# A change to a kernel

A Trainium2 kernel in Tile. Each change is traced through the code before it is run; then its result is given, and at the end why.

## The inputs

From the reference program:

~~~python
D_MODEL = 1024
BATCH = 1
SEQ = 1024
DEPTH = 2
HEAD_DIM = 64
N_A_LAYERS = DEPTH // 2
N_B_LAYERS = DEPTH - N_A_LAYERS
MAIN_W = (3 * D_MODEL) // 4
DIFF_HEADS = MAIN_W // (2 * HEAD_DIM)
DIFF_W = DIFF_HEADS * 2 * HEAD_DIM
SB_HEADS = MAIN_W // HEAD_DIM
SB_W = SB_HEADS * HEAD_DIM
MEM_HEADS = 4
MEM_LEN = 256
MEM_W = D_MODEL - MAIN_W
MEM_HEAD_DIM = MEM_W // MEM_HEADS
MIX_W = DIFF_W + MEM_W
A_IN = 3 * DIFF_W + MEM_W + MIX_W
B_IN = SB_W + MEM_W + MIX_W
ROPE_DIM = HEAD_DIM // 4
ROPE_THETA = 500000.0
BLOCK = 128
EPS = 1e-6
kernel_name = "yoco_diffattn_stickbreak_memory_hybrid"
_drawn_inputs = setup_inputs
def setup_inputs(seed: int = 0) -> dict:
    key = jax.random.key(seed)
    ks = jax.random.split(key, 24)
    nrm = lambda k, shape: jax.random.normal(k, shape, jnp.float32)
    gain = lambda k, shape: 1.0 + 0.02 * nrm(k, shape)
    s_in = D_MODEL ** -0.5
    return {
        "x": nrm(ks[0], (BATCH, SEQ, D_MODEL)),
        "mem": nrm(ks[1], (BATCH, MEM_LEN, D_MODEL)),
        "positions": jnp.broadcast_to(jnp.arange(SEQ, dtype=jnp.int32), (BATCH, SEQ)),
        "a_norm": gain(ks[2], (N_A_LAYERS, D_MODEL)),
        "a_w_in": nrm(ks[3], (N_A_LAYERS, D_MODEL, A_IN)) * s_in,
        "a_q_norm": gain(ks[4], (N_A_LAYERS, HEAD_DIM)),
        "a_k_norm": gain(ks[5], (N_A_LAYERS, HEAD_DIM)),
        "a_lambda_q1": 0.1 * nrm(ks[6], (N_A_LAYERS, HEAD_DIM)),
        "a_lambda_k1": 0.1 * nrm(ks[7], (N_A_LAYERS, HEAD_DIM)),
        "a_lambda_q2": 0.1 * nrm(ks[8], (N_A_LAYERS, HEAD_DIM)),
        "a_lambda_k2": 0.1 * nrm(ks[9], (N_A_LAYERS, HEAD_DIM)),
        "a_subln": gain(ks[10], (N_A_LAYERS, 2 * HEAD_DIM)),
        "a_w_out": nrm(ks[11], (N_A_LAYERS, MIX_W, D_MODEL)) * (MIX_W ** -0.5),
        "kv_norm": gain(ks[12], (D_MODEL,)),
        "w_kv_shared": nrm(ks[13], (D_MODEL, 2 * SB_W)) * s_in,
        "b_norm": gain(ks[14], (N_B_LAYERS, D_MODEL)),
        "b_w_in": nrm(ks[15], (N_B_LAYERS, D_MODEL, B_IN)) * s_in,
        "b_w_out": nrm(ks[16], (N_B_LAYERS, MIX_W, D_MODEL)) * (MIX_W ** -0.5),
        "mem_norm": gain(ks[17], (DEPTH, D_MODEL)),
        "mem_w_kv": nrm(ks[18], (DEPTH, D_MODEL, 2 * MEM_W)) * s_in,
        "mem_q_norm": gain(ks[19], (DEPTH, MEM_HEAD_DIM)),
        "mem_k_norm": gain(ks[20], (DEPTH, MEM_HEAD_DIM)),
    }
def setup_inputs(seed=0):
    import zlib
    import numpy as np
    out = dict(_drawn_inputs(seed))
    spreads = {}
    factors = {'a_norm': 3.328,
     'a_q_norm': 7.348,
     'a_k_norm': 6.316,
     'a_lambda_q1': 5.236,
     'a_lambda_k2': 8.0,
     'a_subln': 6.139,
     'kv_norm': 8.0,
     'b_norm': 8.0,
     'mem_norm': 8.0,
     'mem_q_norm': 8.0,
     'mem_k_norm': 8.0}
    for name, (base, spread) in spreads.items():
        noise = np.random.default_rng([zlib.crc32(name.encode()), seed]).standard_normal(out[name].shape)
        drawn = base * np.exp(spread * noise) if base else spread * noise
        out[name] = __import__('jax').numpy.asarray(drawn.astype(out[name].dtype))
    for name, factor in factors.items():
        out[name] = (out[name] * factor).astype(out[name].dtype)
    return out
~~~

## The kernel

This version passes the check below. Parts that the changes do not touch are left out, as marked.

~~~python
from contextlib import ExitStack
import concourse.bass as bass
import concourse.tile as tile
from concourse import mybir
from concourse._compat import with_exitstack
from concourse.masks import make_identity
F32 = mybir.dt.float32
F32R = mybir.dt.float32r
BF16 = mybir.dt.bfloat16
AF = mybir.ActivationFunctionType
ALU = mybir.AluOpType
AX = mybir.AxisListType
PSUM = bass.MemoryType.PSUM
EPS = 1e-6
LAMBDA_INIT = 0.2
NEG = -1e30
HP = 150
NH = 6
TWO_PI = 6.283185307179586476925286766559
GA, GKV, GB, GM, GS = 0, 8, 16, 24, 40
def _parts(value, bits, n):
    import math
    out = []
    for _ in range(n):
        m, e = math.frexp(value)
        q = math.ldexp(math.floor(m * 2 ** bits), e - bits)
        out.append(q)
        value -= q
        if value <= 0.0:
            break
    return out
@with_exitstack
def trunk(ctx: ExitStack, tc: tile.TileContext, xT, memT, pos, gains, vecs, wA, wAm, wAg, wAo,
          wB, wBm, wBg, wBo, wM, invf, out):
    nc = tc.nc
    P = 128
    V, S, G, T = nc.vector, nc.scalar, nc.gpsimd, nc.tensor
    cst = ctx.enter_context(tc.tile_pool(name="cst", bufs=1))
    hp = ctx.enter_context(tc.tile_pool(name="hp", bufs=2))
    wp = ctx.enter_context(tc.tile_pool(name="wp", bufs=11))
    rawp = ctx.enter_context(tc.tile_pool(name="rawp", bufs=4))
    kp = ctx.enter_context(tc.tile_pool(name="kp", bufs=3))
    vp = ctx.enter_context(tc.tile_pool(name="vp", bufs=3))
    qp = ctx.enter_context(tc.tile_pool(name="qp", bufs=6))
    ep = ctx.enter_context(tc.tile_pool(name="ep", bufs=4))
    wtp = ctx.enter_context(tc.tile_pool(name="wtp", bufs=2))
    wk = ctx.enter_context(tc.tile_pool(name="wk", bufs=2))
    sm = ctx.enter_context(tc.tile_pool(name="sm", bufs=4))
    slp = ctx.enter_context(tc.tile_pool(name="slp", bufs=5))
    drp = ctx.enter_context(tc.tile_pool(name="drp", bufs=1, space=bass.MemoryType.DRAM))
    psc = ctx.enter_context(tc.tile_pool(name="psc", bufs=3, space=PSUM))
    ppj = ctx.enter_context(tc.tile_pool(name="ppj", bufs=2, space=PSUM))
    ptr = ctx.enter_context(tc.tile_pool(name="ptr", bufs=3, space=PSUM))
    y_dr = [drp.tile([2, 8, P, 512], F32, name=f"y_dr{l}") for l in range(2)]
    kv_dr = drp.tile([P, 2, 512], F32, name="kv_dr")
    x1_dr = drp.tile([2, P, 8, 512], F32, name="x1_dr")
    identF = cst.tile([P, P], F32, name="identF")
    make_identity(nc, identF)
    identR = cst.tile([P, P], F32R, name="identR")
    V.tensor_copy(identR, identF)
    maskA = cst.tile([P, 512], BF16, name="maskA")
    V.memset(maskA, 0.0)
    G.affine_select(out=maskA[:, 384:], in_=maskA[:, 384:], pattern=[[-1, P]], compare_op=ALU.is_ge, fill=NEG,
                    base=0, channel_multiplier=1)
    onesD = cst.tile([P, 1], F32, name="onesD")
    V.memset(onesD, 1.0 / 1024.0)
    onesV = cst.tile([P, 1], F32, name="onesV")
    V.memset(onesV, 1.0 / 128.0)
    mhalf = cst.tile([P, 8], F32, name="mhalf")
    V.memset(mhalf, -0.5)
    gn = cst.tile([P, 41], F32, name="gn")
    nc.scalar.dma_start(gn, gains)
    vb = cst.tile([P, 6, 64], F32, name="vb")
    nc.scalar.dma_start(vb, vecs[0:6].partition_broadcast(P))
    V.tensor_scalar(vb[:, 0:6:2, :], vb[:, 0:6:2, :], 0.125, None, ALU.mult)
    pos_i = cst.tile([P, 8], mybir.dt.int32, name="pos_i")
    nc.scalar.dma_start(pos_i, pos)
    def tt(eng, out_, a, b, op):
        eng.tensor_tensor(out_, a, b, op)
    def urgent(off=HP):
        return tc.high_priority(offset=off)
    def rsqrt_pool(t, n):
        with urgent():
            G.tensor_tensor(t, t, mhalf[:, :n], ALU.pow)
    def load_w(src, n, gcols=(), way="pool"):
        raw = rawp.tile([P, 384], F32, name="raw", tag="raw")
        nc.sync.dma_start(raw[:, :n], src)
        w = wp.tile([P, 2, 384], F32R, name="w", tag="w")
        if way == "vector" and gcols:
            for a, b, g in gcols:
                S.activation(w[:, 0, a:b], raw[:, a:b], AF.Copy, scale=g)
                V.scalar_tensor_tensor(w[:, 1, a:b], raw[:, a:b], g, w[:, 0, a:b].bitcast(F32),
                                       ALU.mult, ALU.subtract)
# ... lines 94 to 101 left out
        return w
    def load_packed(src, gbase=None, way="pool"):
        ws = []
        flat = src.rearrange("p k m -> p (k m)")
        for i, k0 in enumerate((0, 3, 6)):
            n = min(3, 8 - k0)
            gc = ()
            if gbase is not None:
                gc = [(j * P, (j + 1) * P, gn[:, gbase + k0 + j:gbase + k0 + j + 1]) for j in range(n)]
            ws.append(load_w(flat[:, k0 * P:(k0 + n) * P], n * P, gc, way))
        return lambda part, kt: ws[kt // 3][:, part, (kt % 3) * P:(kt % 3 + 1) * P]
    r_t = [cst.tile([P, 8], F32, name=f"r_t{l}") for l in range(2)]
    er_t = [cst.tile([P, 8], F32, name=f"er_t{l}") for l in range(2)]
    rb = cst.tile([P, 1024], F32, name="rb")
    def squares(a, x, first):
        if first:
            S.activation(a[:, 0, :], x, AF.Square)
        else:
            S.activation(a[:, 1, :], x, AF.Square)
            tt(V, a[:, 0, :], a[:, 0, :], a[:, 1, :], ALU.add)
    def load_x(src, c, gbase, l, hs, pool, m, st=None):
        st = {} if st is None else st
        def piece(i):
            if i == 0:
                hs[c] = hp.tile([P, 2, 8, 512], F32R, name="h", tag="h")
                if l == 0:
                    st["a"] = ep.tile([P, 2, 512], F32, name="accs", tag="e")
            h = hs[c]
            xs = pool.tile([P, m, 512], F32, name="xs", tag="wT" if pool is wtp else "e")
            nc.sync.dma_start(xs, src[:, m * i:m * i + m, :])
            for j in range(m):
                kt = m * i + j
                if l == 0:
                    squares(st["a"], xs[:, j, :], kt == 0)
                if gbase is None:
                    S.copy(h[:, 0, kt, :], xs[:, j, :])
                    tt(V, h[:, 1, kt, :], xs[:, j, :], h[:, 0, kt, :].bitcast(F32), ALU.subtract)
                else:
                    g = gn[:, gbase + kt:gbase + kt + 1]
                    S.activation(h[:, 0, kt, :], xs[:, j, :], AF.Copy, scale=g)
                    V.scalar_tensor_tensor(h[:, 1, kt, :], xs[:, j, :], g, h[:, 0, kt, :].bitcast(F32),
                                           ALU.mult, ALU.subtract)
        r = r_t[l][:, 4 * c:4 * c + 4]
        def norms():
            ms = ptr.tile([P, 512], F32, name="ms", tag="tr")
            for b in range(4):
                T.matmul(ms[:, b:b + 1], st["a"][:, 0, b * P:(b + 1) * P], onesD, start=True, stop=True)
            V.tensor_scalar(r, ms[:, :4], EPS, None, ALU.add)
            V.tensor_scalar(er_t[l][:, 4 * c:4 * c + 4], r, EPS, None, ALU.mult)
            rsqrt_pool(r, 4)
        def rows():
            t = ptr.tile([P, 512], F32, name="rows", tag="tr")
            for b in range(4):
                T.matmul(t[:, b * P:(b + 1) * P], r[:, b:b + 1].broadcast_to([P, P]), identF,
                         start=True, stop=True)
            S.copy(rb[:, c * 512:(c + 1) * 512], t)
        return [(0, lambda i=i: piece(i)) for i in range(8 // m)], [(40, norms), (880, rows)]
    rope = cst.tile([P, 2, 8, 2, 16], F32, name="rope", tag="tab")
    cg, sg = rope[:, 0], rope[:, 1]
    keep = {}
    def stick_mask():
        m = keep["m"] = cst.tile([P, 1024], BF16, name="stick", tag="tab")
        V.memset(m, 0.0)
        G.affine_select(out=m[:, 896:], in_=m[:, 896:], pattern=[[-1, P]], compare_op=ALU.is_gt, fill=1.0,
                        base=0, channel_multiplier=1)
    def rope_tables():
        tab = ep.tile([P, 12, 64], F32, name="tab", tag="e")
# ... lines 169 to 174 left out
        MAGIC = 12582912.0
        big = TWO_PI * 4096.0
        V.tensor_scalar(m, ang, 1.0 / big, MAGIC, ALU.mult, ALU.add)
        V.tensor_scalar(m, m, MAGIC, None, ALU.subtract)
        for c in _parts(big, 7, 8):
            V.scalar_tensor_tensor(ang, m, -c, ang, ALU.mult, ALU.add)
        V.tensor_scalar(n, ang, 1.0 / TWO_PI, MAGIC, ALU.mult, ALU.add)
        V.tensor_scalar(n, n, MAGIC, None, ALU.subtract)
        for c in _parts(TWO_PI, 11, 4):
            V.scalar_tensor_tensor(ang, n, -c, ang, ALU.mult, ALU.add)
        pi = 3.1415925
        V.tensor_scalar(ang, ang, pi, -pi, ALU.min, ALU.max)
        S.activation(ra, ang, AF.Abs)
        hpi = tab[:, 8, :1]
        V.memset(hpi, TWO_PI / 4.0)
        S.activation(sn, ang, AF.Sin)
        S.activation(cs, ra, AF.Sin, scale=-1.0, bias=hpi)
        sn3 = sn.rearrange("p (b f) -> p b f", f=8)
        cs3 = cs.rearrange("p (b f) -> p b f", f=8)
        nsn = tab[:, 9, :]
        V.tensor_scalar(nsn, sn, -1.0, None, ALU.mult)
        nsn3 = nsn.rearrange("p (b f) -> p b f", f=8)
        for qk in range(2):
            gv = vb[:, qk, :]
            for half in range(2):
                sl = slice(half * 8, half * 8 + 8)
                so = slice(8 - half * 8, 16 - half * 8)
                tt(V, cg[:, :, qk, sl], cs3, gv[:, sl].unsqueeze(1).broadcast_to([P, 8, 8]), ALU.mult)
                tt(V, sg[:, :, qk, sl], nsn3 if half == 0 else sn3,
                   gv[:, so].unsqueeze(1).broadcast_to([P, 8, 8]), ALU.mult)
    nlam = cst.tile([P, 1], F32, name="nlam")
    def lambdas():
        lv = ep.tile([P, 6, 64], F32, name="lv", tag="e")
        nc.scalar.dma_start(lv[:, 0:4, :], vecs[6:10].partition_broadcast(P))
        t = lv[:, 4:6, :]
        d = sm.tile([P, 2], F32, name="ld", tag="ld", bufs=1)
        for i in range(2):
            tt(V, t[:, i, :], lv[:, 2 * i, :], lv[:, 2 * i + 1, :], ALU.mult)
        V.tensor_reduce(d, t, AX.X, ALU.add)
        S.activation(d, d, AF.Exp)
        tt(V, nlam, d[:, 1:2], d[:, 0:1], ALU.subtract)
        V.tensor_scalar(nlam, nlam, LAMBDA_INIT, None, ALU.subtract)
    def new_nat():
        return wk.tile([P, 10, 64], F32R, name="nat", tag="nat", bufs=3)
    def head_rs(ps, ng, er):
        sq = wk.tile([P, 256], F32, name="sq", tag="sq")
        S.activation(sq[:, :ng * 64], ps[:, :ng * 64], AF.Square, scale=0.125)
        ss = sm.tile([P, 4], F32, name="ss", tag="ss")
        V.tensor_reduce(ss[:, :ng], sq[:, :ng * 64].rearrange("p (g d) -> p g d", d=64), AX.X, ALU.add)
        V.tensor_scalar(ss[:, :ng], ss[:, :ng], er, None, ALU.add)
        rsqrt_pool(ss[:, :ng], ng)
        return ss
    def split_qk(A4, scale=None):
        nat = new_nat()
        kd = A4[:, 1, :, :].unsqueeze(2).broadcast_to([P, 2, 2, 64])
        kh = nat[:, 4:8, :].rearrange("p (c e) d -> p c e d", c=2)
        if scale is None:
            S.copy(nat[:, 0:4:3, :], A4[:, 0, :, :])
            S.copy(kh, kd)
        else:
            S.activation(nat[:, 0:4:3, :], A4[:, 0, :, :], AF.Copy, scale=scale)
            S.activation(kh, kd, AF.Copy, scale=scale)
        for i, (lo, hi) in enumerate(((1, 0), (8, 4))):
            o, a, h = nat[:, lo:lo + 2, :], A4[:, i, :, :], nat[:, hi:hi + 4:3, :].bitcast(F32)
            if scale is None:
                tt(G, o, a, h, ALU.subtract)
            else:
                V.scalar_tensor_tensor(o, a, scale, h, ALU.mult, ALU.subtract)
        return nat
    C512, C384, C256 = 648, 489, 327
    def mixed(main, fill):
        r = []
        tm, tf = sum(c for c, _ in main) or 1, sum(c for c, _ in fill) or 1
        i = j = 0
        dm = df = 0.0
        while i < len(main) or j < len(fill):
            if j >= len(fill) or (i < len(main) and dm / tm <= df / tf):
                r.append(main[i])
                i, dm = i + 1, dm + main[i][0]
            else:
                r.append(fill[j])
                j, df = j + 1, df + fill[j][0]
        return r
    def merge(main, fill):
        for _, f in mixed(main, fill):
            f()
    def mm3(o, a, b, first, last):
        T.matmul(o, a[0], b[0], start=first, stop=False)
        T.matmul(o, a[0], b[1], start=False, stop=False)
        T.matmul(o, a[1], b[0], start=False, stop=last)
    def P_chunks(u, b, hs):
        st = {}
        def go(kt):
            if kt == 0:
                st["ps"] = ppj.tile([P, 512], F32, name="pq", tag="pj")
            h, tok, w = hs[b // 4], slice((b % 4) * P, (b % 4 + 1) * P), u.ws[kt]
            mm3(st["ps"][:, :u.n], (h[:, 0, kt, tok], h[:, 1, kt, tok]), (w[:, 0, :u.n], w[:, 1, :u.n]),
                kt == 0, kt == 7)
            if kt == 7:
                u.evac(b, st["ps"])
        c = C384 if u.n == 384 else C256
        return [(c, lambda kt=kt: go(kt)) for kt in range(8)]
    def first_P(u, hs):
        st = []
        def go(kt):
            if kt == 0:
                st.extend(psc.tile([P, 512], F32, name="pq0", tag="sc") for _ in range(3))
                st.append(ptr.tile([P, 512], F32, name="pq0", tag="tr"))
            for b in range(4):
                h, tok, w = hs[0], slice(b * P, (b + 1) * P), u.ws[kt]
                mm3(st[b][:, :u.n], (h[:, 0, kt, tok], h[:, 1, kt, tok]), (w[:, 0, :u.n], w[:, 1, :u.n]),
                    kt == 0, kt == 7)
        def ev(b):
            u.evac(b, st[b])
        return [(4 * C384, lambda kt=kt: go(kt)) for kt in range(8)], [(0, lambda b=b: ev(b)) for b in range(4)]
    silu = {}
    def gate_chunks(l, t, wf, hs, c):
        st = {}
        def go(kt):
            if kt == 0:
                st["ps"] = ppj.tile([P, 512], F32, name="pg", tag="pj")
            f, h, ps = wf[t], hs[c], st["ps"]
            mm3(ps, (f(0, kt), f(1, kt)), (h[:, 0, kt, :], h[:, 1, kt, :]), kt == 0, kt == 7)
            if kt < 7:
                return
            tok = slice(c * 512, c * 512 + 512)
            sl = silu[(l, t, c)] = slp.tile([P, 512], F32, name="sl", tag="sl")
            if l == 0:
                tt(V, sl, ps, rb[:, tok], ALU.mult)
                S.activation(ps, sl, AF.Abs)
                S.activation(ps, ps, AF.Tanh, scale=0.5)
                for o in (0, 256):
                    e = wk.tile([P, 256], F32, name="ge", tag="tmp")
                    G.tensor_scalar(e, sl[:, o:o + 256], 0.0, None, ALU.min)
                    S.activation(e, e, AF.Exp)
                    V.scalar_tensor_tensor(e, ps[:, o:o + 256], 1.0, e, ALU.add, ALU.mult)
                    V.scalar_tensor_tensor(sl[:, o:o + 256], e, 0.5, sl[:, o:o + 256], ALU.mult, ALU.mult)
            else:
                tt(V, sl, ps, rb[:, tok], ALU.mult)
                S.activation(ps, sl, AF.Sigmoid)
                tt(V, sl, sl, ps, ALU.mult)
        return [(C512, lambda kt=kt: go(kt)) for kt in range(8)]
    def silu_cols(l, t, c):
        return silu[(l, t, c // 2)][:, c % 2 * 256:c % 2 * 256 + 256]
    def T_chunks(u, b):
        def keys():
            nat = u.nat[b]
            t = ptr.tile([P, 512], F32, name="ta", tag="tr")
            for i in range(3):
                T.transpose(t.bitcast(F32R)[:, i * P:(i + 1) * P], nat[:, 4 + 2 * i:6 + 2 * i, :], identR)
            o = (b % 4) * P
            with urgent():
                S.copy(u.k[b // 4][:, :, o:o + P], t[:, :384].rearrange("p (g t) -> p g t", g=3))
        def queries():
            nat = u.nat.pop(b)
            t = ptr.tile([P, 512], F32, name="tb", tag="tr")
            for i in range(2):
                T.transpose(t.bitcast(F32R)[:, i * P:(i + 1) * P], nat[:, 2 * i:2 * i + 2, :], identR)
            q = qp.tile([P, 2, P], F32R, name="q", tag="q")
            with urgent():
                S.copy(q, t[:, :256].rearrange("p (g t) -> p g t", g=2))
            u.q[b] = q
        return [(400, keys), (400, queries)]
    def pieces_of(b):
        L = (b + 1) * P
        return [(o, min(512, L - o)) for o in range(0, L, 512)]
    def scores(u, c, b, i):
        o, n = pieces_of(b)[i]
        rows = slice(64 * c, 64 * c + 64)
        q, k = u.q[b], u.k[i]
        sc = psc.tile([P, 512], F32, name="sc", tag="sc")
        m = max(n, 256)
        T.matmul(sc[:, :m], q[:, c, :], k[:, c, :m], start=True, stop=False)
        T.matmul(sc[:, :m], q[rows, c, :], k[rows, 2, :m], start=False, stop=True)
        return sc[:, :n]
    def scores_cost(n):
        return 2 * 0.4245 * max(n, 256) + 30
    def to_wT(w, nk, wT, qo, k0=0):
        t = ptr.tile([P, 512], F32, name="tw", tag="tr")
        for j in range(nk):
            T.transpose(t[:, j * P:(j + 1) * P], w[:, j * P:(j + 1) * P], identF)
        t3 = t[:, :nk * P].rearrange("p (k q) -> p k q", k=nk)
        hi = wT[:, 0, k0:k0 + nk, qo:qo + P]
        with urgent():
            S.copy(hi, t3)
            tt(V, wT[:, 1, k0:k0 + nk, qo:qo + P], t3, hi.bitcast(F32), ALU.subtract)
    def new_wT(n):
        return [wtp.tile([P, 2, 4, 256], F32R, name="wT", tag="wT") for _ in range(n)]
    def causal_wT(u, b, key):
        cc = b // 2
        ng = (2 * cc + 2 + 3) // 4
        def go(g):
            if b % 2 == 0 and g == 0:
                u.wT = new_wT(ng)
                k = 2 * cc + 1
                G.memset(u.wT[k // 4][:, :, k % 4, 0:P].bitcast(F32), 0.0)
            n = min(4, b + 1 - 4 * g)
            to_wT(u.w[key][:, g * 512:g * 512 + n * P], n, u.wT[g], (b % 2) * P)
            if g == (b + 4) // 4 - 1:
                u.w.pop(key)
        return [(109 * min(4, b + 1 - 4 * g), lambda g=g: go(g)) for g in range((b + 4) // 4)]
    def store_y(l, t, c, y):
        nc.sync.dma_start(y_dr[l][c // 2, t, :, (c % 2) * 256:(c % 2) * 256 + 256], y)
    splits = {}
    def y_split(l, c):
        if (l, c) not in splits:
            splits[(l, c)] = hp.tile([P, 2, 8, 512], F32R, name="yh", tag="h")
        return splits[(l, c)]
    def halves(l, t, c, P0, P1):
        tmp = wk.tile([P, 256], F32, name="tmp", tag="tmp")
        y = wk.tile([P, 256], F32, name="y", tag="y")
        S.copy(tmp[0:64, :], P0[64:128, :])
        S.copy(tmp[64:128, :], P1[0:64, :])
        tt(V, y[0:64, :], P0[0:64, :], tmp[0:64, :], ALU.add)
        tt(V, y[64:128, :], P1[64:128, :], tmp[64:128, :], ALU.add)
        tt(G, y, y, silu_cols(l, t, c), ALU.mult)
        yh = y_split(l, c // 2)
        o = slice(c % 2 * 256, c % 2 * 256 + 256)
        S.copy(yh[:, 0, t, o], y)
        tt(G, yh[:, 1, t, o], y, yh[:, 0, t, o].bitcast(F32), ALU.subtract)
    rmem = cst.tile([P, 2], F32, name="rmem")
    ermem = cst.tile([P, 2], F32, name="ermem")
    class MemUnit:
        n = 256
        def __init__(self, l):
            self.l = l
            self.nat, self.q, self.w = {}, {}, {}
        def kv_products(self, banks):
            l = self.l
            st = {}
            def go(kt):
                if kt == 0:
                    pool, tag = banks
                    st["ps"] = [pool.tile([P, 512], F32, name="pm", tag=tag) for _ in range(2)]
                    if l == 0:
                        st["acc"] = wk.tile([P, 256], F32, name="accm", tag="y")
                x = rawp.tile([P, 384], F32, name="raw", tag="raw")[:, :256]
                nc.sync.dma_start(x, memT[:, kt, :])
                g = gn[:, GM + 8 * l + kt:GM + 8 * l + kt + 1]
                hm = wp.tile([P, 2, 384], F32R, name="hm", tag="w")
                S.activation(hm[:, 0, :256], x, AF.Copy, scale=g)
                V.scalar_tensor_tensor(hm[:, 1, :256], x, g, hm[:, 0, :256].bitcast(F32),
                                       ALU.mult, ALU.subtract)
                if l == 0:
                    acc = st["acc"]
                    S.activation(acc if kt == 0 else x, x, AF.Square)
                    if kt:
                        tt(V, acc, acc, x, ALU.add)
                ws = [load_w(wM[l, :, kt, 256 * i:256 * i + 256], 256, way="vector") for i in range(2)]
                for mb in range(2):
                    tok = slice(mb * P, mb * P + P)
                    for i in range(2):
                        mm3(st["ps"][mb][:, 256 * i:256 * i + 256], (hm[:, 0, tok], hm[:, 1, tok]),
                            (ws[i][:, 0, :256], ws[i][:, 1, :256]),
                            kt == 0 and i == 0, kt == 7 and i == 1)
            def take():
                if l == 0:
                    ms = ptr.tile([P, 512], F32, name="ms", tag="tr")
                    for b in range(2):
                        T.matmul(ms[:, b:b + 1], st["acc"][:, b * P:(b + 1) * P], onesD, start=True, stop=True)
                    V.tensor_scalar(rmem, ms[:, :2], EPS, None, ALU.add)
                    V.tensor_scalar(ermem, rmem, EPS, None, ALU.mult)
                    rsqrt_pool(rmem, 2)
                self.kv = []
                for mb in range(2):
                    raw = slp.tile([P, 512], F32, name="kvp", tag="sl")
# ... lines 441 to 445 left out
        def kv_chunks(self):
            l = self.l
            st = {}
            def stats():
                self.km = kp.tile([P, 6, 256], F32R, name="km", tag="k")
                self.vm = vp.tile([P, 2, 4, 2, 64], F32R, name="vm", tag="v")
                st["nat"] = []
                for mb in range(2):
                    ps = self.kv[mb]
                    if l == 1:
                        ps = slp.tile([P, 512], F32, name="kvm", tag="sl")
# ... lines 457 to 462 left out
                    v3 = ps[:, 256:512].rearrange("p (g d) -> p g d", d=64)
                    S.activation(self.vm[:, mb, :, 0, :], v3, AF.Copy, scale=r)
                    V.scalar_tensor_tensor(self.vm[:, mb, :, 1, :], v3, r, self.vm[:, mb, :, 0, :].bitcast(F32),
                                           ALU.mult, ALU.subtract)
                    st["nat"].append(A3)
            def prep(mb, i):
                A3 = st["nat"][mb][:, 2 * i:2 * i + 2, :]
                nat = st["t", mb, i] = new_nat()
                S.copy(nat[:, 0:4, :].rearrange("p (h e) d -> p h e d", e=2),
                       A3.unsqueeze(2).broadcast_to([P, 2, 2, 64]))
                tt(V, nat[:, 4:6, :], A3, nat[:, 0:4:2, :].bitcast(F32), ALU.subtract)
            def turn(mb, i):
                nat = st["t", mb, i]
                ta = ptr.tile([P, 512], F32, name="ta", tag="tr")
                for h in range(3):
                    T.transpose(ta.bitcast(F32R)[:, h * P:(h + 1) * P], nat[:, 2 * h:2 * h + 2, :], identR)
                m = slice(mb * P, mb * P + P)
                S.copy(self.km[:, 2 * i:2 * i + 2, m], ta[:, :256].rearrange("p (g t) -> p g t", g=2))
                S.copy(self.km[:, 4 + i, m], ta[:, 256:384])
# ... lines 482 to 484 left out
        def evac(self, b, ps):
            l = self.l
            rs = head_rs(ps, 4, er_t[l][:, b:b + 1])
            A = wk.tile([P, 256], F32, name="A", tag="A")
# ... lines 489 to 499 left out
        def T(self, b):
            def go():
                nat = self.nat.pop(b)
                ta = ptr.tile([P, 512], F32, name="ta", tag="tr")
                for h in range(4):
                    T.transpose(ta.bitcast(F32R)[:, h * P:(h + 1) * P], nat[:, 2 * h:2 * h + 2, :], identR)
                q = [qp.tile([P, 2, P], F32R, name="q", tag="q") for _ in range(2)]
                for i in range(2):
                    S.copy(q[i], ta[:, 256 * i:256 * i + 256].rearrange("p (g t) -> p g t", g=2))
                self.q[b] = q
            return [(224, go)]
        def S(self, b):
            st = {}
            def go(i):
                if i == 0:
                    st["e"] = ep.tile([P, 1032], F32, name="e", tag="e")
                    st["l"] = sm.tile([P, 4], F32, name="ls", tag="ls")
                sc = psc.tile([P, 512], F32, name="sc", tag="sc")
                q, km = self.q[b], self.km
                rows = slice(64 * i, 64 * i + 64)
                for j in range(2):
                    o = sc[:, j * 256:(j + 1) * 256]
                    T.matmul(o, q[j][:, i, :], km[:, 2 * j + i, :], start=True, stop=False)
                    T.matmul(o, q[j][rows, i, :], km[rows, 4 + j, :], start=False, stop=True)
                nm = sm.tile([P, 2], F32, name="nm", tag="nm")
                V.tensor_reduce(nm, sc.rearrange("p (h m) -> p h m", h=2), AX.X, ALU.max, negate=True)
                e, ls = st["e"][:, 512 * i:512 * i + 512], st["l"][:, 2 * i:2 * i + 2]
                for j in range(2):
                    sl = slice(j * 256, (j + 1) * 256)
                    S.activation(e[:, sl], sc[:, sl], AF.Exp, bias=nm[:, j:j + 1], accum_out=ls[:, j:j + 1])
                V.reciprocal(ls, ls)
                for j in range(2):
                    sl = slice(j * 256, (j + 1) * 256)
                    with urgent():
                        G.tensor_scalar(e[:, sl], e[:, sl], ls[:, j:j + 1], 0.0, ALU.mult, ALU.add)
                if i == 1:
                    self.q.pop(b)
                    self.w[b] = st["e"]
            return [(440, lambda i=i: go(i)) for i in range(2)]
        def W(self, b):
            def go(i):
                if b % 2 == 0 and i == 0:
                    self.wT = new_wT(2)
                to_wT(self.w[b][:, i * 512:(i + 1) * 512], 4, self.wT[i], (b % 2) * P)
                if i == 1:
                    self.w.pop(b)
            def av(i):
                t = ptr.tile([P, 512], F32, name="av", tag="tr")
                for h in range(2):
                    o = t[:, h * 256:(h + 1) * 256]
                    for kb in range(2):
                        st = self.vm[:, kb, 2 * i + h, :, :]
                        wt = self.wT[h][:, :, 2 * i + kb, :]
                        T.matmul(o, st, wt[:, 0, :], start=(kb == 0), stop=False)
                        T.matmul(o, st, wt[:, 1, :], start=False, stop=(kb == 1))
                halves(self.l, 6 + i, b // 2, t[:, 0:256], t[:, 256:512])
            r = [(436, lambda i=i: go(i)) for i in range(2)]
            return r, ([(872, lambda i=i: av(i)) for i in range(2)] if b % 2 else []), []
    class DiffUnit:
        n = 384
        def __init__(self, h):
            self.h = h
            self.k, self.v, self.nat, self.q, self.w, self.l2 = [], [], {}, {}, {}, {}
        def evac(self, b, ps):
            if b % 4 == 0:
                self.k.append(kp.tile([P, 3, 512], F32R, name="k", tag="k"))
                self.v.append(vp.tile([P, 4, 2, P], F32R, name="v", tag="v"))
            r = r_t[0][:, b:b + 1]
            rs = head_rs(ps, 4, er_t[0][:, b:b + 1])
            A = wk.tile([P, 256], F32, name="A", tag="A")
            B = wk.tile([P, 64], F32, name="B", tag="B", bufs=1)
# ... lines 571 to 582 left out
            v = self.v[b // 4][:, b % 4, :, :]
            S.activation(v[:, 0, :], ps[:, 256:384], AF.Copy, scale=r)
            V.scalar_tensor_tensor(v[:, 1, :], ps[:, 256:384], r, v[:, 0, :].bitcast(F32),
                                   ALU.mult, ALU.subtract)
# ... lines 587 to 589 left out
        def T(self, b):
            return T_chunks(self, b)
        def S(self, b):
            L = (b + 1) * P
# ... lines 594 to 596 left out
            def go(c, i):
                if c == 0 and i == 0:
                    if b % 2 == 0:
                        self.l2[b // 2] = sm.tile([P, 2], F32, name="l2", tag="l2")
                    st["l"] = sm.tile([P, 2, 2], F32, name="lsd", tag="ls")
                if i == 0:
                    st["m"] = sm.tile([P, 2], F32, name="nmd", tag="nm")
                    st["sc"] = []
                sc = scores(self, c, b, i)
                st["sc"].append(sc)
                nm, n = st["m"], ps[i][1]
                if i < len(ps) - 1:
                    V.reduce_max(nm[:, 1:2], sc, AX.X)
                    return
                V.tensor_tensor_reduce(sc, sc, maskA[:, 512 - n:], 1.0, NEG, ALU.add, ALU.max, nm[:, 0:1])
                V.tensor_scalar(nm[:, 0:1], nm[:, 0:1], nm[:, 1:2] if two else -1.0, -1.0 if two else None,
                                ALU.max if two else ALU.mult, ALU.mult if two else ALU.bypass)
                e = ep.tile([P, 1032], F32, name="e", tag="e")
                st["e"].append(e)
                for j, (o, n) in enumerate(ps):
                    S.activation(e[:, o:o + n], st["sc"][j], AF.Exp, bias=nm[:, 0:1],
                                 accum_out=st["l"][:, j, c:c + 1])
                if c == 0:
# ... lines 620 to 624 left out
                rat = sm.tile([P, 1], F32, name="rat", tag="rat")
# ... lines 626 to 632 left out
        def W(self, b):
# ... lines 634 to 638 left out
            def av(k0, k1):
                if k0 == 0:
                    st["av"] = ptr.tile([P, 512], F32, name="av", tag="tr")
# ... lines 642 to 650 left out
                sq = wk.tile([P, 256], F32, name="sqo", tag="sq")
                S.activation(sq, o, AF.Square)
                og = wk.tile([P, 256], F32, name="og", tag="tmp")
                V.scalar_tensor_tensor(og, o, gn[:, GS:GS + 1], silu_cols(0, self.h, c), ALU.mult, ALU.mult)
                st["sq"], st["og"] = sq, og
            def fin1():
                sp = ptr.tile([P, 512], F32, name="st", tag="tr")
                for j in range(2):
                    T.matmul(sp[:, j:j + 1], st["sq"][:, j * P:(j + 1) * P], onesV, start=True, stop=True)
                rr = sm.tile([P, 2], F32, name="rr", tag="rr")
                tt(V, rr, sp[:, :2], self.l2.pop(c), ALU.add)
                rsqrt_pool(rr, 2)
                st["rr"] = rr
            def fin2():
                bc = ptr.tile([P, 512], F32, name="bc", tag="tr")
                for j in range(2):
                    T.matmul(bc[:, j * P:(j + 1) * P], st["rr"][:, j:j + 1].broadcast_to([P, P]), identF,
                             start=True, stop=True)
                y = wk.tile([P, 256], F32, name="y", tag="y")
                V.scalar_tensor_tensor(y, st["og"], 1.0 - LAMBDA_INIT, bc[:, :256], ALU.mult, ALU.mult)
                store_y(0, self.h, c, y)
            return (r, [(654, lambda k=k: av(k, k + 2)) for k in range(0, b + 1, 2)], [(20, fin1), (440, fin2)])
    class StickUnit:
        n = 384
        def __init__(self, h):
            self.h = h
            self.k, self.v, self.nat, self.q, self.w = [], [], {}, {}, {}
        def evac(self, b, ps):
            if b % 4 == 0:
                self.k.append(kp.tile([P, 3, 512], F32R, name="k", tag="k"))
                self.v.append(vp.tile([P, 4, 4, 64], F32R, name="v", tag="v"))
            r = r_t[1][:, b:b + 1]
            self.nat[b] = split_qk(ps[:, :256].rearrange("p (a c d) -> p a c d", a=2, c=2), r)
            v = self.v[b // 4][:, b % 4, :, :]
            pv = ps[:, 256:384].rearrange("p (c d) -> p c d", c=2)
            S.activation(v[:, 0:4:3, :], pv, AF.Copy, scale=r)
            V.scalar_tensor_tensor(v[:, 1:3, :], pv, r, v[:, 0:4:3, :].bitcast(F32), ALU.mult, ALU.subtract)
        def T(self, b):
            return T_chunks(self, b)
        def S(self, bc):
            b, c = bc
            L = (b + 1) * P
            ps = pieces_of(b)
            st = {}
            def go(i):
                if i == 0:
                    st["b"] = ep.tile([P, 1032], F32, name="be", tag="e")
                    st["u"] = ep.tile([P, 1032], F32, name="u", tag="e")
                be, u = st["b"], st["u"]
                o, n = ps[i]
                sc = scores(self, c, b, i)
                S.activation(u[:, o:o + n], sc, AF.Sigmoid, scale=-0.125)
                S.activation(be[:, o:o + n], sc, AF.Sigmoid, scale=0.125)
                if i < len(ps) - 1:
                    return
# ... lines 706 to 716 left out
        def W(self, bc):
# ... lines 718 to 722 left out
            def av(k0, k1):
                if c == 0 and k0 == 0:
                    self.avt = wk.tile([P, 256], F32, name="avt", tag="tmp")
                if k0 == 0:
                    self.avp = ptr.tile([P, 512], F32, name="av", tag="tr")
# ... lines 728 to 735 left out
                if c == 0:
                    self.y = wk.tile([P, 256], F32, name="y", tag="y")
                tmp = self.avt
                lo, hi = (slice(0, 64), slice(64, 128))
                d, s_ = (lo, hi) if c == 0 else (hi, lo)
                S.copy(tmp[d, :], o[s_, :])
                tt(V, self.y[d, :], o[d, :], tmp[d, :], ALU.add)
                if c == 1:
                    tt(G, self.y, self.y, silu_cols(1, self.h, cc), ALU.mult)
                    store_y(1, self.h, cc, self.y)
            return r, [(436, lambda k=k: av(k, k + 2)) for k in range(0, b + 1, 2)], []
    def out_proj(l, c, wo):
        st = {}
        x1_st[c] = st
        def load(t):
            yh = y_split(l, c)
            ys = vp.tile([P, 2, 512], F32, name="ys", tag="v")
            nc.sync.dma_start(ys, y_dr[l][c, t:t + 2].rearrange("t p n -> p t n"))
            S.copy(yh[:, 0, t:t + 2, :], ys)
            tt(V, yh[:, 1, t:t + 2, :], ys, yh[:, 0, t:t + 2, :].bitcast(F32), ALU.subtract)
        def go(m, i):
            if i == 0:
                st["f", m] = load_packed(wo[m], way="vector")
                st["ps", m] = ppj.tile([P, 512], F32, name="po", tag="pj")
                if m % 2 == 0:
                    st["res"] = vp.tile([P, 2, 512], F32, name="res", tag="v")
# ... lines 762 to 764 left out
            if i == 7:
                res = st["res"][:, m % 2, :]
                tt(V, res, ps, res, ALU.add)
                if l == 0:
                    if m == 0:
                        st["a"] = kp.tile([P, 2, 512], F32, name="accs", tag="k")
# ... lines 771 to 777 left out
    def spread(a, b):
        return [x for i in range(len(a)) for x in [a[i]] + b[i * len(b) // len(a):(i + 1) * len(b) // len(a)]]
    def plan(l, mem, hs):
        wq, wg, wm = (wA, wAg, wAm) if l == 0 else (wB, wBg, wBm)
        gl = None if l == 0 else GB
        gm = () if l == 0 else [(0, 256, GB)]
        gh = () if l == 0 else [(0, 128, GB), (128, 384, GKV)]
        U = DiffUnit if l == 0 else StickUnit
        groups = [U(h) for h in range(NH)] + [mem]
        wf, fills, ts, ss = {}, {}, {}, {}
        def add(d, n, items):
            d.setdefault(n, []).extend(items)
        def load_gate(t):
            return [(0, lambda: wf.__setitem__(t, load_packed(wg[t], gl)))]
        def load_u(u, ways=("pool",) * 8):
            u.ws = [None] * 8
            src, n, gb = (wm, 256, gm) if u is mem else (wq[u.h], 384, gh)
            def go(kt):
                gc = [(a, b, gn[:, g + kt:g + kt + 1]) for a, b, g in gb]
                u.ws[kt] = load_w(src[:, kt, :], n, gc, ways[kt])
            return [(0, lambda kt=kt: go(kt)) for kt in range(8)]
        def gates(t):
            return gate_chunks(l, t, wf, hs, 0) + gate_chunks(l, t, wf, hs, 1)
        for g, u in enumerate(groups):
            t = 6 if u is mem else u.h
            for b in range(8):
                n = 8 * g + b
                s = n - 3
                early = l == 0 and n < 4
                if g == 0:
                    if b == 0:
                        if l == 0:
                            a, e = first_P(u, hs)
                            s0, s1 = start0(u, wq[0], a, load_gate(0))
                            gs = gates(0)
                            add(fills, 0, s0 + e + gs[:8])
                            add(fills, 1, gs[8:13] + s1 + gs[13:])
                        else:
                            first[l] = load_u(u, ("vector", "vector", "vector", "pool") * 2)
                            add(fills, s, load_gate(0))
                    if l == 1 and b == 3:
                        add(fills, s, gates(0))
                elif b == 0:
                    gs = gates(t)
                    if u is mem:
                        a, (p, e) = mem.kv_chunks()
                        turned = p[:2] + e[:1] + p[2:3] + e[1:2] + p[3:] + e[2:]
                        if l == 0:
                            kv = mem.kv_products((ppj, "pj"))
                            add(fills, s, kv[:4] + spread(kv[4:], load_u(u)))
                            add(fills, s + 1, a + load_gate(6) + gs[:8] + turned + gs[8:])
                        else:
                            add(fills, s - 1, a)
                            add(fills, s, spread(spread(gs, turned), load_u(u)))
                    else:
                        add(fills, s, spread(gs, load_u(u)))
                elif b == 4 and u is mem:
                    add(fills, s, load_gate(7) + gates(7))
                if not early:
                    add(fills, s, P_chunks(u, b, hs))
                if b == 5 and g + 1 < len(groups) - (l == 0):
                    add(fills, s, load_gate(6 if groups[g + 1] is mem else groups[g + 1].h))
                add(ts, 1 + n // 2 if early else n - 1, u.T(b))
                if isinstance(u, StickUnit):
                    if b % 2:
                        add(ss, n, [(u, (b - 1, 0)), (u, (b, 0))])
                        add(ss, n + 1, [(u, (b - 1, 1)), (u, (b, 1))])
                else:
                    add(ss, 2 + n // 2 if early else n, [(u, b)])
        return fills, ts, ss
    def start0(u, wq, products, more):
        pieces, stats = load_x(xT[0], 0, GA, 0, hs0, ep, 2)
        pieces1, stats1 = load_x(xT[1], 1, GA, 0, hs0, wtp, 4)
        u.ws = []
        def w(kt):
            u.ws.append(load_w(wq[:, kt, :], 384))
        r = [(0, rope_tables)]
        for kt in range(8):
            if kt % 2 == 0:
                r.append(pieces[kt // 2])
            r.append((0, lambda kt=kt: w(kt)))
            r.append(products[kt])
        return r + more + pieces1 + stats + [(0, lambdas)], stats1
    first = {}
    def run_layer(l, mem, planned, early, tail):
        fills, ts, ss = planned
        fins = []
        lag = 2 - l
        for n in range(min(fills), max(ss) + lag + 2):
            main = list(early.get(n, []))
            ws, avs = [], []
            nf = []
            for u, a in ss.get(n - lag, []):
                r, av, fin = u.W(a)
                ws.append(r)
                avs.append(av)
                nf += fin
            sc = [u.S(a) for u, a in ss.get(n, [])]
            T_ = ts.get(n, [])
            flat = lambda x: [z for y in x for z in y]
            if l == 0:
                sc = flat(sc)
                main += flat(ws) + fins[:1] + T_ + sc[:2] + flat(avs) + sc[2:] + fins[1:]
            else:
                order = (ws[:1] + [T_] + sc[:1] + ws[1:2] + sc[1:2] + avs + sc[2:] + ws[2:])
                main += flat(order)
            fins = nf
            merge(main, fills.get(n, []) + tail.get(n, []))
        for _, f in fins:
            f()
    x1_st = {}
    hs0, hs1 = [None, None], [None, None]
    mems = [MemUnit(0), MemUnit(1)]
    NS = 8 * (NH + 1)
    def ends(l, wo):
        load0, go0 = out_proj(l, 0, wo)
        load1, go1 = out_proj(l, 1, wo)
        tail = {NS - 5: load0, NS - 3: go0[0:6] + go0[8:14], NS - 2: go0[6:8] + go0[14:24],
                NS - 1: go0[24:36], NS: load1 + go0[36:48], NS + 1: go0[48:56]}
        return tail, go0[56:], go1
    tail, go0, go1 = ends(0, wAo)
    run_layer(0, mems[0], plan(0, mems[0], hs0), {}, tail)
    planned = plan(1, mems[1], hs1)
    kv = mems[1].kv_products((psc, "sc"))
    p0, s0 = load_x(x1_dr[0], 0, None, 1, hs1, ep, 2, x1_st[0])
    p1, s1 = load_x(x1_dr[1], 1, None, 1, hs1, ep, 2, x1_st[1])
    rest = p0 + go1[:24] + s0[:1] + go1[24:32] + s0[1:] + go1[32:57] + first[1] + go1[57:]
    merge(kv, go0 + rest[:-8])
    merge([], rest[-8:])
    merge([], p1)
    stick_mask()
    tail, go0, go1 = ends(1, wBo)
    run_layer(1, mems[1], planned, {-1: s1[:1], 0: s1[1:]}, tail)
    merge([], go0 + go1)
def _layout(inputs):
    import numpy as np
    f = {k: np.asarray(v) for k, v in inputs.items()}
    c = np.ascontiguousarray
    def kt(w):
        return w.reshape(8, 128, -1).transpose(1, 0, 2)
    def mt(w):
        return c(w.reshape(8, 128, 8, 128).transpose(2, 1, 0, 3))
    a = {}
    x = f["x"][0]
    a["xT"] = c(x.reshape(2, 512, 8, 128).transpose(0, 3, 2, 1))
    a["memT"] = c(kt(f["mem"][0].T))
    a["pos"] = c(f["positions"][0].reshape(8, 128).T)
    cols = [f["a_norm"][0], f["kv_norm"], f["b_norm"][0], f["mem_norm"][0], f["mem_norm"][1]]
    a["gains"] = c(np.concatenate([v.reshape(8, 128).T for v in cols] + [f["a_subln"][0][:, None]], axis=1))
    a["vecs"] = c(np.stack([f["a_q_norm"][0], f["a_k_norm"][0], f["mem_q_norm"][0], f["mem_k_norm"][0],
                            f["mem_q_norm"][1], f["mem_k_norm"][1], f["a_lambda_q1"][0],
                            f["a_lambda_k1"][0], f["a_lambda_q2"][0], f["a_lambda_k2"][0]]))
    w = f["a_w_in"][0]
    heads = []
    for h in range(6):
        s = [w[:, o + k * 384 + h * 64:o + k * 384 + h * 64 + 64] for o in (0, 768) for k in (0, 1)]
        heads.append(kt(np.concatenate(s + [w[:, 1536 + h * 128:1536 + h * 128 + 128]], axis=1)))
    a["wA"] = c(np.stack(heads))
    a["wAm"] = c(kt(w[:, 2304:2560]))
    a["wAg"] = mt(w[:, 2560:3584])
    a["wAo"] = mt(f["a_w_out"][0])
    w, s = f["b_w_in"][0], f["w_kv_shared"]
    heads = []
    for h in range(6):
        o = slice(h * 128, h * 128 + 128)
        heads.append(kt(np.concatenate([w[:, :768][:, o], s[:, :768][:, o], s[:, 768:][:, o]], axis=1)))
    a["wB"] = c(np.stack(heads))
    a["wBm"] = c(kt(w[:, 768:1024]))
    a["wBg"] = mt(w[:, 1024:2048])
    a["wBo"] = mt(f["b_w_out"][0])
    a["wM"] = c(np.stack([kt(f["mem_w_kv"][l]) for l in range(2)]))
    a["invf"] = (np.float32(500000.0) ** (-np.arange(0, 16, 2, dtype=np.float32) / np.float32(16))).astype(np.float32)
    return a
_INS = ["xT", "memT", "pos", "gains", "vecs", "wA", "wAm", "wAg", "wAo", "wB", "wBm", "wBg", "wBo", "wM", "invf"]
def kernel(**inputs):
    import numpy as _np
    import concourse.bacc as _bacc
    import concourse.tile as _tile
    from concourse import mybir as _mybir
    from concourse.bass_utils import run_bass_kernel_spmd as _run
    lay = _layout(inputs)
    nc = _bacc.Bacc("TRN2", target_bir_lowering=False, num_devices=1)
    arrays, args = {}, []
    for name in _INS:
        a = lay[name]
        arrays[f"in_{name}_dram"] = a
        args.append(nc.dram_tensor(f"in_{name}_dram", a.shape, _mybir.dt.from_np(a.dtype), kind="ExternalInput").ap())
    args.append(nc.dram_tensor("out_0_dram", (2, 8, 128, 512), _mybir.dt.from_np(_np.dtype("float32")), kind="ExternalOutput").ap())
    with _tile.TileContext(nc, schedule_with_timeline_sim=True) as tc:
        with tc.manual_schedule(engines={_mybir.EngineType.PE}):
            trunk(tc, *args)
    r = _run(nc, [arrays], core_ids=[0])
    o = r.results[0]["out_0_dram"]
    return _np.ascontiguousarray(o.transpose(0, 3, 1, 2).reshape(1, 1024, 1024))
~~~

## The check

Each version is built for the chip and then run in the instruction-level simulator with its race detector on. The run must end, and the outputs must be finite and agree with the reference within bounds. A version can fail by a data race, a semaphore race, a deadlock, NaN or inf, wrong values, a read of memory that it has not written, or a refusal by the build. The simulator fills memory that was never written with NaN and refuses most reads of bytes that still belong to an earlier tile. Tile gives a tile its slot at its first write; tiles of one tag take their slots in the order in which the code first writes them, while other ready work may be reordered; a deadlock over slots is found when the kernel is built.

## Change 1, to the kernel above

~~~diff
--- before.py
+++ after.py
@@ -301,14 +301,16 @@
             sl = silu[(l, t, c)] = slp.tile([P, 512], F32, name="sl", tag="sl")
             if l == 0:
                 tt(V, sl, ps, rb[:, tok], ALU.mult)
-                S.activation(ps, sl, AF.Abs)
-                S.activation(ps, ps, AF.Tanh, scale=0.5)
                 for o in (0, 256):
+                    g = sl[:, o:o + 256]
+                    a = wk.tile([P, 256], F32, name="ga", tag="y")
                     e = wk.tile([P, 256], F32, name="ge", tag="tmp")
-                    G.tensor_scalar(e, sl[:, o:o + 256], 0.0, None, ALU.min)
+                    S.activation(a, g, AF.Abs)
+                    G.tensor_scalar(e, g, 0.0, None, ALU.min)
+                    S.activation(a, a, AF.Tanh, scale=0.5)
                     S.activation(e, e, AF.Exp)
-                    V.scalar_tensor_tensor(e, ps[:, o:o + 256], 1.0, e, ALU.add, ALU.mult)
-                    V.scalar_tensor_tensor(sl[:, o:o + 256], e, 0.5, sl[:, o:o + 256], ALU.mult, ALU.mult)
+                    V.scalar_tensor_tensor(e, a, 1.0, e, ALU.add, ALU.mult)
+                    V.scalar_tensor_tensor(g, e, 0.5, g, ALU.mult, ALU.mult)
             else:
                 tt(V, sl, ps, rb[:, tok], ALU.mult)
                 S.activation(ps, sl, AF.Sigmoid)
@@ -877,7 +879,7 @@
             flat = lambda x: [z for y in x for z in y]
             if l == 0:
                 sc = flat(sc)
-                main += flat(ws) + fins[:1] + T_ + sc[:2] + flat(avs) + sc[2:] + fins[1:]
+                main += fins[:1] + flat(ws) + T_ + sc[:2] + flat(avs) + fins[1:] + sc[2:]
             else:
                 order = (ws[:1] + [T_] + sc[:1] + ws[1:2] + sc[1:2] + avs + sc[2:] + ws[2:])
                 main += flat(order)
~~~

### Trace

1. The diff, in order.
 - Gate tail, layer 0, whole-bank work: `S.activation(ps, sl, AF.Abs)` and the in-place Tanh on `ps` (tag `pj`) go away.
 - Gate tail, per half: a new tile `ga` [128, 256] F32, pool `wk`, tag `y` (bufs=2), takes Abs and Tanh. `ge` (tag `tmp`, bufs=2) stays. `g` is a view of `sl`.
 - `run_layer`, layer 0: `fins[:1]` moves ahead of `flat(ws)`, and `fins[1:]` moves ahead of `sc[2:]`. This touches fin1 and fin2, with their `ptr` banks and the `sq`, `rr`, `tmp` and `y` tiles.

2. Values and operands. Is the arithmetic the same? `a` = tanh(|g|/2) and `e` = exp(min(g,0)); then `(a+1)*e`, times 0.5, times g. That equals the old formula, half by half. `a` is SBUF fp32, written by ScalarE before its Tanh and before VectorE reads it, and GpSimd reads only `g` in SBUF. `g` is overwritten only by the last line of its own half, after that half's reads. `ps` is last read by `tt(V, sl, ps, rb[:, tok], ALU.mult)`, so the bank frees earlier. Legal and equal; tag `y` already holds tiles of this shape, so no space is added.

3. Does fin1 find its data when it precedes `ws`? It reads `st["sq"]`, written by the previous n's last `av`, and `self.l2.pop(c)`, made by S two or more n earlier. fin1 reads nothing that `ws` makes. fin2 reads `st["rr"]` and `st["og"]`, both made before it. Nothing is read before it is written.

4. Who holds tag `tmp` for long? `og` is written in the last `av`: `V.scalar_tensor_tensor(og, o, gn[:, GS:GS + 1], silu_cols(...))`. It is last read in fin2: `V.scalar_tensor_tensor(y, st["og"], 1.0 - LAMBDA_INIT, bc[:, :256], ...)`. So `og` is released only by an instruction that must first obtain a `y` slot. The new `ga` competes for that slot, and `ga` is released only by `V.scalar_tensor_tensor(e, a, 1.0, e, ...)`, which needs `e` in tag `tmp`. The question is whether both `og` slots can be taken when a gate tail falls before a fin2.

5. When are two `og` alive? For head 0, `add(ss, 2 + n // 2 if early else n, ...)` puts S(0), S(1) at n=2 and S(2), S(3) at n=3. With `lag = 2`, W(0), W(1) run at n=4 and W(2), W(3) at n=5. The start of W is left out (as is part of `av`); the finishing tile is per pair c, as `self.l2.pop(c)` and `store_y(0, self.h, c, y)` show, so the odd b finishes it. Then og(c=0) is written at n=4, its fins run at n=5, and og(c=1) is written by the last `av` at n=5. The new main has `flat(avs) + fins[1:]`, so og(c=1) is written before fin2(c=0). From there until fin2(c=0), both `tmp` slots hold `og`.

6. Fills at n=5. Group g=1, b=0 has n=8, s=5: `spread(gs, load_u(u))` with 16 gate chunks of 648 and loads of cost 0, then `P_chunks` of 8 × 489. tf = 10368 + 3912 = 14280. Gate chunk 8 ends c=0 and chunk 16 ends c=1 (kt == 7).

7. Main at n=5, by cost: fin1 20; ws 327 (b=2) and 436 (b=3), reading `r` as `causal_wT`; T_ 400 + 400; sc[:2] for b=5, with pieces 512 and 256, about 465 + 247; av 654, 654; fin2 440; sc[2:] 465 + 247. The S cost list is left out and is taken from `scores_cost`. tm is about 4755.

8. The merge by hand, rule `dm / tm <= df / tf`.
 - First trip: fin1 goes at 0, then fills follow in proportion.
 - Middle: chunk 8 (c=0) is emitted once df reaches 5184, well before the last av. Only og(c=0) is live then, so `ge` turns over in the other slot and both `ga` tiles free.
 - Last av: dm before it is 20+763+800+712+654 = 2949, or 0.620, so df must reach 8857. That is 14 chunks (9072).
 - fin2: dm is 3603, or 0.758, so df must reach 10820. Chunks 15 (9720) and 16 (10368) go first, then one P chunk (10857). Only then comes fin2.
 Gate chunk 16, with its tail, therefore lies between og(c=1) and fin2(c=0). The margin is wide: any fin2 threshold above 9720 and last-av threshold at or below 9720 gives this order, so the unseen cost list would have to be far off to alter it.

9. Slots after chunk 16. Order in tag `tmp`: og(c=0), the c=0 gate's two `ge`, og(c=1), then the new `ge`(0), `ge`(256). Order in tag `y`: the new `ga`(0), `ga`(256), then `y` of fin2(c=0).
 - `ga`(0) gets a slot, and `ga`(256) the other; Abs needs only `sl`.
 - `ge`(0) needs a `tmp` slot: it waits for og(c=0) or og(c=1).
 - og(c=0) is released by fin2's write of `y`; og(c=1) by fin2(c=1) at n=6, whose `y` comes later still.
 - fin2's `y` needs a `y` slot: it waits for `ga`(0) or `ga`(256).
 - `ga`(0) is released by the product with `ge`(0); `ga`(256) by the product with `ge`(256), which is behind `ge`(0).
 The ring closes: ge → og → y → ga → ge. Reordering cannot open it, because first writes of one tag keep code order.

10. Why the ring was absent earlier: Abs and Tanh lived in `ps`, so a waiting `ge` held a `pj` bank and no `y` slot. fin2 could take `y`, free `og`, and let `ge` proceed.

11. Remaining place: `accm` also sits in tag `y` from kt=0 to `take`, at n=45. It alone takes one slot, and gates(6) are queued at n=46, after it. No further fault is needed there.

12. Weighing. Values, operands and bank use are sound; the fault is the slot ring at n=5, met in layer 0 whatever the engine timing, since merge order is fixed in Python. The forecast is a deadlock over slots, found when the kernel is built. The residual doubt is the unseen S and W lines that set the merge costs.

Verdict before the run: it deadlocks (chance of passing: 6 in 100).

### Result

The version deadlocked.

~~~text
DeadlockException: Deadlock detected!
Tile stick_8934 (needed by I-8935, InstMemset from kernel.py::164) is waiting for a slot of tag 'tab' of pool 'cst' (bufs=1); all of that tag's slots are held by rope_138.
Tile w_2087 (needed by I-2088, InstTensorScalarPtr from kernel.py::98) is waiting for a slot of tag 'w' (without tag= or offset=, a tile's tag is its name) of pool 'wp' (bufs=11); all of that tag's slots are held by w_1054, w_1070, w_1086, w_1121, w_1141, w_1159, w_1180, w_1209, w_1854, w_1859, w_1864.
Tile y_1219 (needed by I-1220, InstTensorScalarPtr from kernel.py::672) is waiting for a slot of tag 'y' (without tag= or offset=, a tile's tag is its name) of pool 'wk' (bufs=2); all of that tag's slots are held by ga_1191, ga_1199.
Tile ge_1192 (needed by I-1194, InstTensorScalarPtr from kernel.py::309) is waiting for a slot of tag 'tmp' of pool 'wk' (bufs=2); all of that tag's slots are held by og_1176, og_973.
Tile raw_2172 (needed by I-2173, InstDMACopy from kernel.py::87) is waiting for a slot of tag 'raw' (without tag= or offset=, a tile's tag is its name) of pool 'rawp' (bufs=4); all of that tag's slots are held by raw_2085, raw_2101, raw_2117, raw_2152.
Tile st_1525 (needed by I-1526, InstMatmult from kernel.py::661) is waiting for a slot of tag 'tr' of pool 'ptr' (bufs=3); all of that tag's slots are held by av_1450, bc_1216, bc_1349.
If the tiles on a line above must be live at the same time, raise bufs= for their tag or give some of them another tag.
  line 968, in kernel: with _tile.TileContext(nc, schedule_with_timeline_sim=True) as tc:
~~~

## Trying a fix

Steps 8 and 9 found it: og_1176 and og_973 hold tag `tmp` against ge_1192, while ga_1191 and ga_1199 hold tag `y` against y_1219. The other four lines likely follow. The repair puts fin2 before `flat(avs)`, so the old `og` is released before its successor is written.

~~~diff
--- before.py
+++ after.py
@@ -880,5 +880,5 @@
             if l == 0:
                 sc = flat(sc)
-                main += fins[:1] + flat(ws) + T_ + sc[:2] + flat(avs) + fins[1:] + sc[2:]
+                main += fins[:1] + flat(ws) + T_ + sc[:2] + fins[1:] + flat(avs) + sc[2:]
             else:
                 order = (ws[:1] + [T_] + sc[:1] + ws[1:2] + sc[1:2] + avs + sc[2:] + ws[2:])
~~~

At n=5, fin2(c=0) now precedes the last `av`, so one `og` at most spans a gate tail and `ge` always has the other `tmp` slot; both `ga` tiles can then free `y`. No tile or byte is added. The `bc` bank is taken before the `av` bank is opened, which eases tag `tr`. The risk is the PE order around fin2's wait for `rr`, or a tag `tmp` or `y` user in left-out lines. A pass is likely. Chance of passing: 88 in 100.

The patched version passed the check.

The run confirms that moving fin2 ahead of `flat(avs)` cures the fault for the check; on a chip the patched version was not run. Step 7's costs rest partly on left-out lines. The change's early fins and per-half `ga` stay. What it gives up is the `av` work between fin1 and fin2. `ga` still shares tag `y`, and no other printed place needs mending.

## Why change 1 failed

First writes within one tag keep code order, by the stated slot rule, so a ring closes when every slot of one tag is held by tiles whose release needs a slot of a second tag, while every slot of that second tag is held by tiles whose release needs a tile of the first tag that has no slot yet. Here the first tag is `tmp`, held by two `og`, and the second is `y`, held by two `ga`.

By the same counts, the kernel before the change also let a gate tail fall between the second `og` and the older fin2. What protected it was that Abs and Tanh stayed in `ps`, so a waiting `ge` held no `y` slot and fin2 could free its `og`.

On a chip. The build stops while the instructions are being ordered, so no program exists and nothing reaches a chip.

The trace in hindsight. Steps 8 and 9 decided it, and both hold: the message prints step 9's ring, and its tile names fit step 8's order of second `og`, gate tail, older fin2; likely at n=5, since the message gives no n.

The costs in steps 7 and 8 rested partly on left-out lines of S and W, as the trace said. Recounted, 2949/4755 = 0.620 and 3603/4755 = 0.758, with thresholds of about 8856 and 10820. The failing run fits a gate tail inside that window. The pass of the patched version, which only moves fin2, agrees that its place in `main` mattered.

To carry over. When a new temporary joins an existing tag, list what it waits for while holding that slot, and check whether a long-lived tile of the awaited tag is released only by an instruction that needs a slot of the joined tag.
